# A change to a kernel

A Trainium2 kernel in Tile. Each change is traced through the code before it is run; then its result is given, and at the end why.

## The inputs

From the reference program:

~~~python
D_MODEL = 1024
BATCH = 1
SEQ = 512
DEPTH = 2
N_EVEN = (DEPTH + 1) // 2
N_ODD = DEPTH // 2
D_PLE = 256
D_FF = 4 * D_MODEL
DN_ALPHA = (2.0 * DEPTH) ** 0.25
DN_BETA = (8.0 * DEPTH) ** -0.25
LN_EPS = 1e-5
NEG = -1e30
A_HEADS = 4
A_DH = D_MODEL // 8
A_W = A_HEADS * A_DH
A_CONV = 4
A_CHUNK = 64
B_HEADS = 8
B_DH = 64
B_W = B_HEADS * B_DH
B_KV = 2
B_HPG = B_HEADS // B_KV
B_KVW = B_KV * B_DH
B_CMP_LEN = 32
B_CMP_STRIDE = 16
B_CMP_HID = 128
B_SEL_BLK = 64
B_SEL_N = 16
B_WIN = 512
B_QBLK = 64
C_HEADS = 8
C_DN = 128
C_DR = 64
C_DV = 128
C_QL = 512
C_KVL = 256
C_IDX_HEADS = 8
C_IDX_DH = 64
C_IDX_DR = 32
C_TOPK = 256
C_QBLK = 128
ROPE_BASE = 10000.0
EVEN_SIZES = (A_W, A_W, A_W, A_W, A_HEADS, A_HEADS, B_W, B_KVW, B_KVW, B_KVW, B_KVW, B_KVW, B_KVW, 3 * B_HEADS)
ODD_SIZES = (C_QL, C_KVL, C_DR, C_IDX_DH, C_IDX_HEADS)
D_MIX = D_MODEL
HG_HEADS = 4
HG_DK = 64
HG_DV = 64
HG_QK = HG_HEADS * HG_DK
HG_W = HG_HEADS * HG_DV
GD_HEADS = 4
GD_DK = 128
GD_DV = 128
def setup_inputs(seed=0):
    out = dict(first_inputs(seed))
    for name, value in second_inputs(seed + 1).items():
        if name != "x":
            out[name + "_2"] = value
    return out
def setup_inputs(seed=0):
    import zlib
    import numpy as np
    out = dict(_drawn_inputs(seed))
    spreads = {}
    factors = {'e_a_i_b': 8.0,
     'e_a_norm': 8.0,
     'e_b_cmp_pos': 8.0,
     'e_b_cmp_w1': 4.584,
     'e_b_g_b': 8.0,
     'o_q_norm': 8.0,
     'o_kv_norm': 8.0,
     'o_w_iq': 3.028,
     'o_ik_g': 8.0,
     'o_ik_b': 8.0,
     'norm_ffn1_2': 4.694,
     'norm_mix_2': 2.804,
     'hg_norm_w_2': 8.0,
     'gd_norm_w_2': 5.548,
     'rg_br_2': 8.0,
     'rg_bi_2': 5.247,
     'norm_ffn2_2': 6.059,
     'norm_final_2': 2.823}
    for name, (base, spread) in spreads.items():
        noise = np.random.default_rng([zlib.crc32(name.encode()), seed]).standard_normal(out[name].shape)
        drawn = base * np.exp(spread * noise) if base else spread * noise
        out[name] = jnp.asarray(drawn.astype(out[name].dtype))
    for name, factor in factors.items():
        out[name] = (out[name] * factor).astype(out[name].dtype)
    return out
~~~

## The kernel

This version passes the check below. Parts that the changes do not touch are left out, as marked.

~~~python
import math
from contextlib import ExitStack
import numpy as np
import concourse.bass as bass
from concourse import mybir
F32 = mybir.dt.float32
F32R = mybir.dt.float32r
I32 = mybir.dt.int32
AF = mybir.ActivationFunctionType
OP = mybir.AluOpType
AX = mybir.AxisListType
PSUM = bass.MemoryType.PSUM
T = 512
D = 1024
KD = 8
DFF1 = 4096
DFF2 = 2816
CH = 512
NCH = 1104
NCOL = 332
NROW = 168
LOOK = 3
NEG = -1e30
ALPHA = (2.0 * 2) ** 0.25
LN_EPS = 1e-5
EPS = 1e-6
C_ID, C_U, C_NEG, C_LV, C_CMA, C_CM1, C_INV = 0, 128, 256, 384, 1408, 1536, 1664
C_N = 1712
def constants():
    c = np.zeros((128, C_N), np.float32)
    i = np.arange(128)
    c[:, C_ID:C_ID + 128] = np.eye(128)
    c[:, C_U:C_U + 128] = i[:, None] <= i[None, :]
    c[:, C_NEG:C_NEG + 128] = np.where(i[None, :] > i[:, None], NEG, 0.0)
    for l in range(7):
# ... lines 36 to 42 stand in the diff
        c[:, C_CMA + 32 * q:C_CMA + 32 * q + 32] = np.where(ok, 0.0, NEG)
        c[:, C_CM1 + 32 * q:C_CM1 + 32 * q + 32] = ok
    for o, d in ((0, 64), (32, 32)):
        inv = np.float32(10000.0) ** (-np.arange(0, d, 2, dtype=np.float32) / np.float32(d))
        c[:, C_INV + o:C_INV + o + d // 2] = inv[None, :].astype(np.float32)
    return c
HT = ([("kz%d%d" % (b, g), 1) for b in range(2) for g in range(2)] + [("bq%d" % c, 1) for c in range(4)] + [("aq%d" % c, 1) for c in range(8)]
      + [("so%d" % c, 1) for c in range(4)] + [("n_p", 8), ("VA", 4)],
      [("CQHL", 8), ("TMP", 8), ("QN", 8), ("QRF", 4), ("ZI", 4)])
class Parts:
    def __init__(self, parts):
        self.parts = parts
    def __getitem__(self, i):
        return self.parts[i[1]]
class K:
    def __init__(self, tc, ap, inp):
        self.tc, self.nc, self.ap, self.inp = tc, tc.nc, ap, inp
        self.es = ExitStack()
        self.wall = np.zeros((NCH, 128, CH), np.float32)
        self.cols_a = np.zeros((128, NCOL), np.float32)
        self.rows_a = np.zeros((1, NROW), np.float32)
        self.ncol = 0
        self.nrow = 0
        self.wpos = 0
        self.wemit = 0
        self.look = LOOK
        self.wt = {}
    def pool(self, name, bufs, **k):
        return self.es.enter_context(self.tc.tile_pool(name=name, bufs=bufs, **k))
    def wfill(self, upto, pin=lambda i: i):
        nc = self.nc
        while self.wemit < min(upto, NCH):
# ... lines 75 to 80 left out
            pin(nc.vector.tensor_tensor(out=lo, in0=raw, in1=hi.bitcast(F32), op=OP.subtract))
# ... lines 82 to 96 left out
    def cols(self, v):
        v = np.asarray(v, np.float32)
        if v.ndim == 1:
            v = v.reshape(-1, 128).T if v.size % 128 == 0 else np.pad(v, (0, 128 - v.size))[:, None]
# ... lines 101 to 106 left out
    def rows(self, pool, v, name):
        v = np.asarray(v, np.float32).reshape(-1)
# ... lines 109 to 113 left out
        a = self.ap['rows']
# ... lines 115 to 120 left out
    def bank(self, tag):
        return self.p_ps[tag].tile([128, 512], F32, name="p" + tag)
# ... lines 123 to 126 left out
    def fms(self, xh, xl, ws, order=None):
        n = ws[0].shape[0] // 128
        pss = [self.dps() for _ in ws]
        order = order or list(range(n))
        for j, k in enumerate(order):
# ... lines 132 to 137 left out
        for ps in pss:
# ... lines 139 to 141 left out
    def tm(self, xh, xl, w):
        n, N = w.shape[0] // 128, w.shape[1]
        pss = [self.bank(z) for z in "ddds"]
        for k in range(n):
            wh, wl = self.w(w[k * 128:(k + 1) * 128])
            for i in range(4):
                s = slice(i * 128, i * 128 + 128)
                self.mm3(pss[i][:, :N], xh[:, k, s], xl[:, k, s], wh, wl, k == 0, k == n - 1)
        return pss
    def rowb(self, out, col):
        self.nc.tensor.matmul(out, col.to_broadcast([128, 128]), self.ID, start=True, stop=True)
# ... lines 153 to 159 left out
    def weave(self, *items):
        live = [[g, n, 0] for g, n in items]
        while live:
            live.sort(key=lambda e: e[2] / e[1])
            for e in live:
                try:
                    r = next(e[0])
                except StopIteration:
                    live.remove(e)
                    break
                if r is not False:
                    e[2] += 1
                    break
            else:
                raise RuntimeError("nothing can go on")
# ... lines 175 to 179 left out
    def conv(self, t, ps, rb, cw, half, bias=None):
# ... lines 181 to 183 left out
        if rb is None:
            nc.scalar.activation(pad[:, 4:], ps, AF.Copy, scale=half)
        else:
            nc.vector.scalar_tensor_tensor(out=pad[:, 4:], in0=ps, scalar=half, in1=rb, op0=OP.mult, op1=OP.mult)
        if bias is None:
            nc.scalar.activation(t, pad[:, 4:4 + T], AF.Copy, scale=cw[:, 3:4])
# ... lines 190 to 195 left out
        t.matmul(ps, ah, bh, start=first, stop=False)
        t.matmul(ps, ah, bl, start=False, stop=False)
        t.matmul(ps, al, bh, start=False, stop=last)
    def fm(self, xh, xl, w, tag="d"):
        ps = self.bank(tag)
        n = w.shape[0] // 128
        w = np.pad(w, ((0, 0), (0, 128 - w.shape[1])))
# ... lines 203 to 206 left out
    def split(self, hi, lo, src):
        self.nc.scalar.activation(hi, src, AF.Copy)
        self.nc.vector.tensor_tensor(out=lo, in0=src, in1=hi.bitcast(F32), op=OP.subtract)
    def tr(self, out, src, kp=128):
        self.nc.tensor.transpose(out, src, self.ID[:kp, :kp])
    def rsqrt(self, pool, v, n, name):
        nc = self.nc
        y = pool.tile([128, n], F32, name=name + "y")
        nc.vector.tensor_scalar(y.bitcast(I32), v.bitcast(I32), -0.5, float(0x5f3759df), op0=OP.mult, op1=OP.add)
# ... lines 216 to 245 left out
    def ln_begin(self, acc, alpha):
# ... lines 247 to 249 left out
        sh = self.p_x.tile([128, T], F32, name="rb")
        nc.scalar.activation(sh, pm, AF.Copy, scale=2.0)
        nc.vector.scalar_tensor_tensor(out=acc, in0=sh, scalar=-4.0, in1=acc, op0=OP.mult, op1=OP.add)
        for c in (4, 5, 6, 7, 0, 1, 2, 3):
            if c >= 4 and alpha is not None:
                nc.vector.scalar_tensor_tensor(out=X[:, c], in0=X[:, c], scalar=alpha, in1=sh, op0=OP.mult, op1=OP.subtract)
            else:
                nc.vector.tensor_tensor(out=X[:, c], in0=X[:, c], in1=sh, op=OP.subtract)
# ... lines 258 to 269 left out
    def resid_norm(self, pss, alpha, g, b, fill):
# ... lines 271 to 273 left out
        for c, ps in enumerate(pss):
            if c < 4 and alpha is not None:
# ... lines 276 to 280 left out
            elif c < 7:
# ... lines 282 to 284 left out
            elif 3 < c < 7:
# ... lines 286 to 292 left out
        sl = [slice(i * 128, (i + 1) * 128) for i in range(4)]
        def total(out, a):
            for i, s in enumerate(sl):
# ... lines 296 to 310 left out
        pin(nc.vector.scalar_tensor_tensor(out=v, in0=pv[:, 0:4], scalar=LN_EPS, in1=v, op0=OP.add, op1=OP.subtract))
# ... lines 312 to 318 left out
        sub = lambda e, c: e.tensor_tensor(out=X[:, c], in0=X[:, c], in1=nb, op=OP.subtract)
# ... lines 320 to 328 left out
        XH, XL = self.xhl()
        def mul(c):
            z = X[:, c] if c > 1 else self.p_wk.tile([128, T], F32, name="t0")
            pin(nc.vector.tensor_tensor(out=z, in0=X[:, c], in1=rb if c else pr, op=OP.mult))
            pin(nc.scalar.activation(XH[:, c], z, AF.Identity, bias=b[:, c:c + 1], scale=g[:, c:c + 1]))
            if c > 1:
                pin(nc.scalar.activation(X[:, c], z, AF.Identity, bias=b[:, c:c + 1], scale=g[:, c:c + 1]))
# ... lines 336 to 341 left out
        def low(e, c):
            i = e.tensor_tensor(out=XL[:, c], in0=X[:, c], in1=XH[:, c].bitcast(F32), op=OP.subtract)
            if e is nc.vector:
# ... lines 345 to 369 left out
    def rms_begin(self, g):
        nc, X = self.nc, self.X
        XH, XL = self.xhl()
        acc = self.p_x.tile([128, T], F32, name="acc")
        for c in range(8):
            nc.scalar.activation(XH[:, c], X[:, c], AF.Copy, scale=g[:, c:c + 1])
            nc.vector.scalar_tensor_tensor(out=XL[:, c], in0=X[:, c], scalar=g[:, c:c + 1], in1=XH[:, c].bitcast(F32), op0=OP.mult, op1=OP.subtract)
# ... lines 377 to 393 left out
    def first_layer(self, i):
# ... lines 395 to 397 left out
        with ExitStack() as es:
            pool = es.enter_context(TP("mix"))
            if i == 0:
                XH, XL = self.xhl()
# ... lines 402 to 423 left out
            if self.ap.get('stop') == "mix%d" % i:
                for c, ps in enumerate(pss):
                    nc.vector.scalar_tensor_tensor(out=self.X[:, c], in0=self.X[:, c], scalar=ALPHA, in1=ps, op0=OP.mult, op1=OP.add)
                return self.stop("mix%d" % i)
            XH, XL = self.resid_norm(pss, ALPHA, self.cols(inp['ln1_g'][i]), self.cols(inp['ln1_b'][i]), ple)
# ... lines 429 to 431 left out
            for half in range(2):
# ... lines 433 to 438 left out
                for m, ps in enumerate(self.fm_seq(XH, XL, [w1[:, o + m * 128:o + (m + 1) * 128] for m in range(16)])):
# ... lines 440 to 445 left out
                if half == 0:
                    for c, ps in enumerate(pss):
                        nc.vector.scalar_tensor_tensor(out=self.X[:, c], in0=self.X[:, c], scalar=ALPHA, in1=ps, op0=OP.mult, op1=OP.add)
            XH, XL = self.resid_norm(pss, None, self.cols(inp['ln2_g'][i]), self.cols(inp['ln2_b'][i]), ple)
            assert not left
            for m, ps in enumerate(self.fm_seq(XH, XL, split8(inp['ple_gate_w'][i]))):
# ... lines 452 to 455 left out
            if i == 0:
                XH, XL = self.xhl()
# ... lines 458 to 461 left out
    def rope(self, wk, dst, x1, x2, c, s, nh, name):
        nc = self.nc
        sh = [128, nh, x1.shape[-1]]
        cb, sb = c[:, None, :].to_broadcast(sh), s[:, None, :].to_broadcast(sh)
        a, b = wk.tile(sh, F32, name=name + "a"), wk.tile(sh, F32, name=name + "b")
# ... lines 467 to 469 left out
        nc.vector.tensor_tensor(out=dst[:, :, 0:h], in0=a, in1=b, op=OP.subtract)
        a, b = wk.tile(sh, F32, name=name + "a"), wk.tile(sh, F32, name=name + "b")
# ... lines 472 to 474 left out
    def rope_tables(self, mp, wk):
        nc = self.nc
        pi32 = wk.tile([128, 4], I32, name="rt_p")
# ... lines 478 to 487 left out
        c2 = float(np.float32(np.round((two_pi - c1) * 2 ** 21) / 2 ** 21))
        c3 = float(np.float32(two_pi - c1 - c2))
        magic = 12582912.0
        for name, q, sh in (("cos", 0.25, math.pi / 2), ("sin", 0.0, 0.0)):
# ... lines 492 to 494 left out
            nc.vector.tensor_scalar(k, k, magic, None, op0=OP.subtract)
# ... lines 496 to 499 left out
            if sh:
                nc.vector.tensor_scalar(r, r, sh, None, op0=OP.add)
# ... lines 502 to 505 left out
    def ffn(self, i, n):
        nc, inp = self.nc, self.inp
        with ExitStack() as es:
# ... lines 509 to 517 left out
            for j, ps in enumerate(self.fm_seq(XH, XL, ws)):
# ... lines 519 to 533 left out
    def sum_sq(self, m):
        nc = self.nc
        if m == 0:
# ... lines 537 to 539 left out
            nc.scalar.activation(self.X[:, 0], self.X[:, 0], AF.Copy, scale=self.g[:, 0:1])
# ... lines 541 to 543 left out
        nc.scalar.activation(self.X[:, m], self.X[:, m], AF.Copy, scale=self.g[:, m:m + 1])
        if m < 7:
            nc.gpsimd.tensor_tensor(out=self.acc, in0=self.acc, in1=self.sq7, op=OP.add)
    def softplus(self, wk, x, out, n, name):
# ... lines 548 to 550 left out
        nc.scalar.activation(t, t, AF.Exp, scale=-1.0)
# ... lines 552 to 554 left out
        nc.vector.scalar_tensor_tensor(out=d, in0=u, scalar=-1.0, in1=t, op0=OP.add, op1=OP.subtract)
# ... lines 556 to 559 left out
        nc.vector.tensor_tensor(out=u, in0=u, in1=d, op=OP.subtract)
        nc.vector.scalar_tensor_tensor(out=out, in0=x, scalar=0.0, in1=u, op0=OP.max, op1=OP.add)
    def final(self):
        nc, X = self.nc, self.X
        pc = self.mps()
        for i in range(4):
            s = slice(i * 128, (i + 1) * 128)
# ... lines 567 to 573 left out
        for i in range(4):
            for b in range(2):
# ... lines 576 to 581 left out
                else:
                    nc.scalar.activation(o, pt, AF.Copy, scale=y[:, i:i + 1])
                (nc.scalar if n % 2 else nc.sync).dma_start(out=self.ap['out'][i * 128:(i + 1) * 128, b * 512:(b + 1) * 512], in_=o)
                n += 1
    def even_mixer(self, mp, XH, XL):
        nc, inp = self.nc, self.inp
        w = inp['e_w_in'][0]
        o_q, o_k, o_v, o_o, o_i, o_f, o_bq, o_kc, o_vc, o_ks, o_vs, o_kw, o_vw, o_g = np.cumsum(
# ... lines 590 to 609 left out
        with ExitStack() as es:
            c1 = es.enter_context(self.tc.tile_pool(name="ec1", bufs=1, reuse_waits="tile"))
            bg_r = self.rows(c1, inp['e_b_g_b'][0], "bg_r")
            ib, fb = self.cols(inp['e_a_i_b'][0]), self.cols(inp['e_a_f_b'][0])
            U2 = []
            p3 = self.fms(XH, XL, [cut(o, 128) for o in (o_kc, o_vc, o_ks)])
# ... lines 616 to 618 left out
            selected(0, p3[2])
            for j in range(2):
                ps = p3[j]
# ... lines 622 to 635 left out
            pss = self.tm(XH, XL, np.concatenate([cut(o_vs, 128), cut(o_vw, 128), cut(o_g, 24), cut(o_i, 4), cut(o_f, 4)], 1))
# ... lines 637 to 641 left out
            nc.scalar.activation(GT, GT, AF.Tanh, scale=0.5)
            nc.vector.tensor_scalar(GT, GT, 0.5, 0.5, op0=OP.mult, op1=OP.add)
            for j in range(2):
# ... lines 645 to 656 left out
                for g in range(2):
                    gs = slice(g * 64, g * 64 + 64)
# ... lines 659 to 674 left out
            nc.scalar.activation(ta, ta, AF.Exp, scale=-1.0)
            nc.scalar.activation(ta, ta, AF.Ln, bias=1.0)
            nc.vector.scalar_tensor_tensor(out=fr, in0=fr, scalar=0.0, in1=ta, op0=OP.min, op1=OP.subtract)
            nc.vector.tensor_tensor_scan(tb, fr, Z4, 0.0, op0=OP.add, op1=OP.add)
            nc.vector.tensor_tensor(out=ms, in0=ms, in1=tb, op=OP.subtract)
            nc.vector.tensor_tensor_scan(ta, ms, Z4, 0.0, op0=OP.max, op1=OP.max)
            nc.vector.scalar_tensor_tensor(out=tb, in0=tb, scalar=-1.0, in1=ta, op0=OP.mult, op1=OP.subtract)
            pc = self.bank("s")
            for i in range(4):
                qs = slice(i * 128, (i + 1) * 128)
# ... lines 685 to 688 left out
            nc.scalar.activation(fcol.rearrange("p a b -> p (a b)"), pc[:, 16:32], AF.Exp)
            nc.vector.tensor_scalar(rcol.rearrange("p a b -> p (a b)"), pc[:, 32:48], -1.0, None, op0=OP.mult)
            selected(1, self.fm(XH, XL, cut(o_kw, 128)))
            for c in range(4):
                ps = self.fm(XH, XL, np.concatenate([cut(o_bq + c * 64, 64), cut(o_bq + (c + 4) * 64, 64)], 1))
                nc.scalar.activation(BQ[c], ps, AF.Copy, scale=64 ** -0.5)
# ... lines 695 to 700 left out
        SO = [mp.tile([128, T], F32, name="so%d" % m) for m in range(4)]
        done = set()
        ngc = self.cols(inp['e_a_norm'][0])
        def dense():
            for h in range(4):
# ... lines 706 to 711 left out
                nc.scalar.activation(SO[h], ps, AF.Tanh, scale=0.5)
                done.add(h)
                yield
        with ExitStack() as es:
            wk = es.enter_context(self.tc.tile_pool(name="ewk", bufs=2, reuse_waits="tile"))
            self.weave((dense(), 17), (self.nsa(wk, mp, BQ, BH, K0, KZ, VSW, GT, KC, VC, NG, RES), 128),
                       (self.mlstm(wk, done, QK, VA, rcol, mcol, fcol, U, SO, ngc, RES), 35))
# ... lines 719 to 728 left out
    def mlstm(self, wk, done, QK, VA, rcol, mcol, fcol, U, SO, ngc, RES):
        nc = self.nc
        for h in range(4):
# ... lines 732 to 739 left out
            ST = wk.tile([128, 10, 128], F32, name="ml_s")
            off = [0, 4, 7, 9]
            for s in range(4):
                n = T - 128 * s
                st = ST[:, off[s]:off[s] + 4 - s].rearrange("p a b -> p (a b)")
# ... lines 745 to 749 left out
                nc.scalar.activation(W[:, :n], W[:, :n], AF.Exp)
# ... lines 751 to 757 left out
            for p in range(2):
                po = self.bank("t")
                for t in (2 * p, 2 * p + 1):
                    o = 256 * (t % 2)
                    for s in range(t + 1):
                        nc.tensor.matmul(po[:, o:o + 129], ST[:, off[s] + t - s], VA[:, s, h], start=s == 0, stop=s == t)
                ts = slice(2 * p, 2 * p + 2)
# ... lines 765 to 769 left out
                for t in (2 * p, 2 * p + 1):
                    o = 256 * (t % 2)
                    nc.scalar.activation(hc[:, t], po[:, o:o + 128], AF.Copy, scale=den[:, t:t + 1])
# ... lines 773 to 781 left out
            for t in range(4):
                nc.vector.tensor_scalar(hc[:, t], hc[:, t], mv[:, t, 0:1], y[:, t:t + 1], op0=OP.subtract, op1=OP.mult)
                self.tr(pt[:, t * 128:(t + 1) * 128], hc[:, t])
            nc.scalar.activation(RES[:, h], pt, AF.Copy, scale=ngc[:, h:h + 1])
            nc.vector.scalar_tensor_tensor(out=RES[:, h], in0=SO[h], scalar=1.0, in1=RES[:, h], op0=OP.add, op1=OP.mult)
            yield
    def nsa(self, wk, mp, BQ, BH, K0, KZ, VSW, GT, KC, VC, NG, RES):
# ... lines 789 to 795 left out
        def cmp_scores(i):
            qs = slice(i * 128, i * 128 + 128)
# ... lines 798 to 802 left out
            nc.vector.tensor_tensor(out=E, in0=pc[:, :256].rearrange("p (h m) -> p h m", h=8),
                                    in1=CMA[:, None, i * 32:i * 32 + 32].to_broadcast(S8), op=OP.add)
            mx = wk.tile([128, 8], F32, name="n_mx")
            nc.vector.tensor_reduce(out=mx, in_=E, axis=AX.X, op=OP.max)
            nc.vector.tensor_tensor(out=E, in0=E, in1=mx[:, :, None].to_broadcast(S8), op=OP.subtract)
            nc.scalar.activation(E, E, AF.Exp)
# ... lines 809 to 812 left out
            nc.gpsimd.tensor_tensor(out=E, in0=E, in1=CM1[:, None, i * 32:i * 32 + 32].to_broadcast(S8), op=OP.mult)
            nc.gpsimd.tensor_tensor(out=E, in0=E, in1=mx[:, :, None].to_broadcast(S8), op=OP.mult)
            return E
        def cmp_pv(i, E):
            po[i] = self.bank("o")
            for g in range(2):
# ... lines 819 to 823 left out
                o = slice(g * 64, g * 64 + 64)
                nc.tensor.matmul(po[i][o], VC[:, o], et, start=True, stop=False)
        def pv(u):
# ... lines 827 to 839 left out
            if b == 1 and g == 1:
                qs = slice(i * 128, i * 128 + 128)
                nc.scalar.activation(RES[:, 4:8, qs], po.pop(i).rearrange("p (c q) -> p c q", c=4), AF.Copy)
        n_unit = 0
        for i in range(4):
            qs = slice(i * 128, i * 128 + 128)
# ... lines 846 to 848 left out
            for b in range(2):
                for g in range(2):
# ... lines 851 to 853 left out
                    for c in range(4):
                        h = g * 4 + c
                        pS = self.bank("s")
                        gs = slice(g * 64, g * 64 + 64)
# ... lines 858 to 867 left out
                        nc.scalar.activation(Pt[:, :n], pS[:, :n], AF.Exp, bias=nm, accum_out=sm)
# ... lines 869 to 881 left out
    def odd_mixer_in(self, mp, wk, w, XH, XL):
# ... lines 883 to 898 left out
        ig = self.rows(mp, inp['o_ik_g'][0], "ig_r")
        ibr = self.rows(mp, inp['o_ik_b'][0], "ib_r")
# ... lines 901 to 903 left out
        def normed(src, n, vo, dim, gain, H, L):
# ... lines 905 to 907 left out
            for c in range(n):
# ... lines 909 to 911 left out
                nc.scalar.activation(H[:, c], pt, AF.Copy, scale=gain[:, c:c + 1])
                nc.vector.scalar_tensor_tensor(out=L[:, c], in0=pt, scalar=gain[:, c:c + 1], in1=H[:, c].bitcast(F32), op0=OP.mult, op1=OP.subtract)
        pA = self.tm(XH, XL, w[:, :512])
        for i in range(4):
            nc.scalar.activation(TMP[:, i], pA[i], AF.Copy)
            j = self.p_wk.tile([128, T], F32, name="t0")
            nc.scalar.activation(j, TMP[:, i], AF.Square, scale=512 ** -0.5, accum_out=vq[:, i:i + 1])
# ... lines 919 to 921 left out
        for i in range(4):
            nc.scalar.activation(CK[:, i], pB[i][:, :392], AF.Copy)
            j = self.p_wk.tile([128, T], F32, name="t0")
            nc.scalar.activation(j[:, :256], CK[:, i, :256], AF.Square, scale=1.0 / 16, accum_out=vq[:, 4 + i:5 + i])
# ... lines 926 to 956 left out
        for i in range(4):
            t = wk.tile([128, 64], F32, name="o_ik")
            nc.vector.tensor_scalar(t, CK[:, i, 320:384], mv[:, i, 0:1], yk[:, i:i + 1], op0=OP.subtract, op1=OP.mult)
# ... lines 960 to 972 left out
        for b in range(2):
            r = slice(b * 64, b * 64 + 64)
# ... lines 975 to 1006 left out
        def index():
            isc = {}
            def scores(i):
                n = 128 * (i + 1)
                isc[i] = mp.tile([128, n], F32, name="isc%d" % i)
                for h in range(8):
# ... lines 1013 to 1016 left out
                    nc.scalar.activation(r, r, AF.Copy, scale=WI[:, i, h:h + 1])
# ... lines 1018 to 1021 left out
            def top(i):
# ... lines 1023 to 1029 left out
                nc.vector.tensor_scalar(BM[i], rep, 1.0, 1e30, op0=OP.subtract, op1=OP.mult)
# ... lines 1031 to 1034 left out
        def attend():
# ... lines 1036 to 1038 left out
            sc = 192 ** -0.5
# ... lines 1040 to 1042 left out
            def pv(i, h, slot):
# ... lines 1044 to 1055 left out
                if hh == 3:
                    qs = slice(i * 128, (i + 1) * 128)
                    p3 = po.rearrange("p (a b) -> p a b", a=4)
                    self.split(Y[0][:, h - 3:h + 1, qs], Y[1][:, h - 3:h + 1, qs], p3)
            for i in range(4):
# ... lines 1061 to 1063 left out
                qs = slice(i * 128, (i + 1) * 128)
                for h in range(8):
# ... lines 1066 to 1076 left out
                    nc.vector.tensor_scalar(nm, nm, sc, None, op0=OP.mult)
# ... lines 1078 to 1081 left out
                    nc.scalar.activation(Pt[:, :n], pS[:, :n], AF.Exp, bias=nm, scale=sc, accum_out=sm)
                    nc.vector.reciprocal(sm, sm)
                    nc.scalar.activation(Pt[:, :n], Pt[:, :n], AF.Copy, scale=sm)
# ... lines 1085 to 1094 left out
                pv(*u)
        self.weave((queries(), 13), (index(), 65), (attend(), 32))
        return Y[0], Y[1], inp['o_w_out'][0], None
    def hybrid(self, l):
        nc, inp = self.nc, self.inp
        w = inp['w_in_2'][l]
        cs = np.cumsum([0, 256, 256, 256, 256, 512, 512, 512, 512, 4, 4, 256, 256])
        HQ, HF, HI, HG, GQ, GK, GV, GZ, GB, GA, RX, RG = [int(c) for c in cs[:12]]
        cut = lambda o, n: w[:, o:o + n]
        W = [128, 4, 128]
        with ExitStack() as es:
            mp = es.enter_context(self.tc.tile_pool(name="hyb%d" % l, bufs=1, reuse_waits="tile"))
            XH, XL, y, rb = self.rms_begin(self.cols(inp['norm_mix_2'][l]))
            U = self.cst(mp, C_U, 128, "U")
            LV = mp.tile([128, 8, 128], F32, name="LV")
            nc.sync.dma_start(out=LV.rearrange("p a b -> p (a b)"), in_=self.ap['cst'][:, C_LV:C_LV + 1024])
            RES = [mp.tile([128, T], F32, name="res%d" % j) for j in range(2)]
            gp = es.enter_context(self.tc.tile_pool(name="gdp%d" % l, bufs=1, reuse_waits="tile"))
            hp = es.enter_context(self.tc.tile_pool(name="hgp%d" % l, bufs=1, reuse_waits="tile"))
            wk = es.enter_context(self.tc.tile_pool(name="hwk%d" % l, bufs=2, reuse_waits="tile"))
            V = hp.tile([128, 4, 256], F32, name="h_v")
            ba = hp.tile([128, 4, 8], F32, name="ba")
            pss = self.tm(XH, XL, np.concatenate([cut(HI, 256), cut(GB, 4), cut(GA, 4)], 1))
            for i in range(4):
                nc.scalar.activation(V[:, i], pss[i][:, :256], AF.Copy, scale=y[:, i:i + 1])
                nc.vector.tensor_scalar(ba[:, i], pss[i][:, 256:264], y[:, i:i + 1], None, op0=OP.mult)
            gd = self.gd_gates(gp, hp, l, ba, U)
            hg = self.hg_project(hp, l, cut, XH, XL, rb, HQ, HF, HG)
            hgen = self.hg(hp, wk, l, hg + (V,), LV)
            def half(n):
                for _ in range(n):
# ... lines 1126 to 1132 stand in the diff
            wo = inp['w_out_2'][l]
            ya, yb = hp.tile([128, 2, T], F32R, name="r_tt"), hp.tile([128, 2, T], F32R, name="r_gt")
            pre = []
            for src, hi, lo in ((hg[3][0], yb[:, 0], lambda: yb[:, 1]), (RES[0], ya[:, 0], lambda: hp.tile([128, T], F32R, name="h_g0")),
                                (RES[1], ya[:, 1], lambda: mp.tile([128, T], F32R, name="res0"))):
                nc.scalar.activation(hi, src, AF.Copy)
                lo = lo()
                nc.vector.tensor_tensor(out=lo, in0=src, in1=hi.bitcast(F32), op=OP.subtract)
                pre.append((hi, lo))
            def early():
                for m in range(8):
                    ps = self.dps()
                    for j, k in enumerate((0, 6, 7)):
                        wh, wl = self.w(wo[k * 128:(k + 1) * 128, m * 128:(m + 1) * 128])
                        self.mm3(ps, wh, wl, pre[j][0], pre[j][1], j == 0, j == 2)
                    nc.vector.tensor_tensor(out=self.X[:, m], in0=ps, in1=self.X[:, m], op=OP.add)
                    yield
# ... lines 1150 to 1156 stand in the diff
            for h in range(4):
                self.split(YH[:, 1 + h], YL[:, 1 + h], gd['Z'][h])
            for m, ps in enumerate(self.fm_seq(YH, YL, [wo[128:768, m * 128:(m + 1) * 128] for m in range(8)])):
                nc.vector.tensor_tensor(out=self.X[:, m], in0=ps, in1=self.X[:, m], op=OP.add)
        return self.stop("hyb%d" % l)
    def gd_gates(self, gp, hp, l, ba, U):
        nc, inp = self.nc, self.inp
        g = {}
        dtr = self.rows(hp, inp['gd_dt_bias_2'][l], "dtr")
        alr = self.rows(hp, inp['gd_a_log_2'][l], "alr")
        f = lambda a: a.rearrange("p a b -> p (a b)")
        c4 = lambda n: gp.tile([128, 4, 4], F32, name="g_" + n)
        g['bt'], g['gl'], g['cum'], g['ec'], g['rq'] = [c4(n) for n in ("bt", "gl", "cum", "ec", "rq")]
        nc.scalar.activation(g['bt'], ba[:, :, 0:4], AF.Sigmoid)
        ax = hp.tile([128, 16], F32, name="g_ax")
        a3 = ax.rearrange("p (a b) -> p a b", a=4)
        nc.vector.tensor_tensor(out=a3, in0=ba[:, :, 4:8], in1=dtr[:, None, :].to_broadcast([128, 4, 4]), op=OP.add)
        sp = hp.tile([128, 16], F32, name="g_spo")
        self.softplus(hp, ax, sp, 16, "g_sp")
        nc.scalar.activation(alr, alr, AF.Exp)
        nc.vector.scalar_tensor_tensor(out=g['gl'], in0=sp.rearrange("p (a b) -> p a b", a=4), scalar=-1.0, in1=alr[:, None, :].to_broadcast([128, 4, 4]), op0=OP.mult, op1=OP.mult)
        pc = self.bank("t")
        nc.tensor.matmul(pc[:, :16], U, f(g['gl']), start=True, stop=True)
        nc.vector.tensor_copy(out=f(g['cum']), in_=pc[:, :16])
        nc.scalar.activation(g['ec'], g['cum'], AF.Exp)
        for n in ("Q", "KF", "KT", "VB"):
            g[n] = gp.tile([128, 4, T], F32, name="g_" + n)
        g['Z'] = [gp.tile([128, T], F32, name="g_z%d" % h) for h in range(4)]
        return g
    def gd_project(self, gp, wk, l, cut, XH, XL, rb, offs, g):
        nc, inp = self.nc, self.inp
# ... lines 1188 to 1196 left out
        def post(kind, h, t, sq):
# ... lines 1198 to 1209 left out
            if kind == "Q":
# ... lines 1211 to 1222 left out
        DL = {"KF": 3, "Q": 3, "V": 2}
        for h in range(4):
            for kind, o in (("KF", GK), ("Q", GQ), ("V", GV)):
# ... lines 1226 to 1228 left out
                t = g[kind][:, h] if kind != "V" else wk.tile([128, T], F32, name="h_e")
# ... lines 1230 to 1242 left out
    def gd(self, hp, wk, g, U, LV, nwc):
        nc = self.nc
        W = [128, 4, 128]
        bank = lambda t: self.bank(t).rearrange("p (h t) -> p h t", h=4)
        col = lambda a: a[:, :, None].to_broadcast(W)
        row = lambda a: a[:, None, :].to_broadcast(W)
# ... lines 1249 to 1255 left out
        cs = [slice(c * 128, (c + 1) * 128) for c in range(4)]
        for c in range(4):
            bt, cum = g['bt'][:, c], g['cum'][:, c]
            pc, pk, pq = bank("s"), bank("t"), bank("d")
            for h in range(4):
                nc.tensor.matmul(pc[:, h], g['gl'][:, c, h:h + 1].to_broadcast([128, 128]), U, start=True, stop=True)
# ... lines 1262 to 1264 left out
            for h in range(4):
                nc.tensor.matmul(pq[:, h], g['KF'][:, h, cs[c]], g['Q'][:, h, cs[c]], start=True, stop=True)
            dT = hp.tile(W, F32, name="g_dT")
            for h in range(4):
                nc.scalar.activation(dT[:, h], pc[:, h], AF.Relu, scale=-1.0, bias=cum[:, h:h + 1])
            nc.scalar.activation(dT, dT, AF.Exp, scale=-1.0)
            nc.vector.tensor_tensor(out=lc[:, c, 0], in0=pc[:, :, 127], in1=cum, op=OP.subtract)
            nc.vector.tensor_copy(out=lc[:, c, 1], in_=pc[:, :, 127])
            nc.scalar.activation(lc[:, c], lc[:, c], AF.Exp)
            if c:
                E = hp.tile(W, F32, name="g_E")
                nc.scalar.activation(E, pc, AF.Exp)
# ... lines 1277 to 1280 left out
            if c:
                nc.gpsimd.tensor_tensor(out=g['Q'][:, :, cs[c]], in0=g['Q'][:, :, cs[c]], in1=E, op=OP.mult)
            B = wk.tile(W, F32, name="g_B")
            nc.vector.tensor_tensor(out=B, in0=AT[c], in1=row(LV[:, 0]), op=OP.mult)
            nc.vector.tensor_tensor(out=Yt[c], in0=row(self.ID), in1=B, op=OP.subtract)
# ... lines 1286 to 1290 left out
        for lv in range(1, 7):
            m = 1 << lv
# ... lines 1293 to 1295 left out
            def second(c):
                z = zs[c]
                if lv < 6:
# ... lines 1299 to 1301 left out
                    nc.vector.tensor_tensor(out=part(Xt[c], 0), in0=part(Xt[c], 0), in1=part(px, 0), op=OP.subtract)
# ... lines 1303 to 1305 left out
                nc.vector.tensor_tensor(out=part(Yt[c], 1), in0=part(Yt[c], 1), in1=part(py, 1), op=OP.subtract)
            for c in range(4):
                B = wk.tile(W, F32, name="g_B")
                (nc.vector if c % 2 else nc.gpsimd).tensor_tensor(out=B, in0=AT[c], in1=row(LV[:, lv]), op=OP.mult)
# ... lines 1310 to 1345 left out
        for c in range(4):
            vn = Xt[c]
            if c:
                pv = bank("s")
                for h in range(4):
                    nc.tensor.matmul(pv[:, h], AT[c][:, h], S[:, h], start=True, stop=True)
                nc.vector.tensor_tensor(out=vn, in0=vn, in1=pv, op=OP.subtract)
            Sn = S
            if c < 3:
                pS = bank("t")
                for h in range(4):
                    nc.tensor.matmul(pS[:, h], g['KT'][:, h, cs[c]], vn[:, h], start=True, stop=True)
                Sn = wk.tile(W, F32, name="g_S")
                if c:
                    for h in range(4):
                        nc.vector.scalar_tensor_tensor(out=Sn[:, h], in0=S[:, h], scalar=lc[:, c, 1, h:h + 1], in1=pS[:, h], op0=OP.mult, op1=OP.add)
                else:
                    nc.scalar.activation(Sn, pS, AF.Copy)
            po = bank("d")
            for h in range(4):
                if c:
                    nc.tensor.matmul(po[:, h], g['Q'][:, h, cs[c]], S[:, h], start=True, stop=False)
                nc.tensor.matmul(po[:, h], sT[c][:, h], vn[:, h], start=c == 0, stop=True)
            S = Sn
            o = g['VB'][:, :, cs[c]]
            nc.vector.tensor_tensor(out=o, in0=po, in1=col(g['rq'][:, c]), op=OP.mult)
            sq = hp.tile(W, F32, name="g_dT")
            nc.scalar.activation(sq, o, AF.Square, scale=128 ** -0.5)
            sc = ss[:, c]
            nc.vector.tensor_reduce(out=sc, in_=sq, axis=AX.X, op=OP.add)
            nc.vector.tensor_scalar(sc, sc, EPS, None, op0=OP.add)
            yo = self.rsqrt(wk, sc, 4, "g_yo")
            nc.vector.tensor_tensor(out=o, in0=o, in1=col(yo), op=OP.mult)
            if c:
                out(c - 1)
            yield
# ... lines 1382 to 1388 stand in the diff
            a, b = self.cols(inp['hg_lb_2'][0]), self.cols(inp['hg_lb_2'][1])
            lb = hp.tile([128, 2], F32, name="h_lb")
            nc.vector.tensor_tensor(out=lb, in0=b, in1=a, op=OP.subtract)
            nc.scalar.activation(lb, lb, AF.Sigmoid)
            om = hp.tile([128, 2], F32, name="h_om")
            nc.vector.tensor_scalar(om, lb, -1.0, 1.0, op0=OP.mult, op1=OP.add)
        Q, KK, CU, G = [], [], [], []
        for c in range(2):
            ps = self.fm(XH, XL, cut(HF + c * 128, 128))
            x = hp.tile([128, T], F32, name="h_c%d" % c)
            nc.vector.tensor_tensor(out=x, in0=ps, in1=rb, op=OP.mult)
            nc.scalar.activation(x, x, AF.Sigmoid)
            if l == 1:
                nc.vector.tensor_scalar(x, x, om[:, c:c + 1], lb[:, c:c + 1], op0=OP.mult, op1=OP.add)
            k = hp.tile([128, T], F32, name="h_k%d" % c)
            nc.vector.tensor_scalar(k, x, -1.0, 1.0, op0=OP.mult, op1=OP.add)
            nc.vector.tensor_scalar(x, x, 2.0 ** -64, None, op0=OP.max)
            KK.append(k)
            CU.append(x)
        for c in range(2):
            lf = self.p_wk.tile([128, T], F32, name="t0")
            nc.scalar.activation(lf, CU[c], AF.Ln)
            nc.vector.tensor_tensor_scan(CU[c], RM.rearrange("p a b -> p (a b)"), lf, 0.0, op0=OP.mult, op1=OP.add)
        for o, out, n in ((HQ, Q, "q"), (HG, G, "g")):
            for c in range(2):
                ps = self.fm(XH, XL, cut(o + c * 128, 128))
                q = hp.tile([128, T], F32, name="h_%s%d" % (n, c))
                nc.vector.scalar_tensor_tensor(out=q, in0=ps, scalar=0.5, in1=rb, op0=OP.mult, op1=OP.mult)
                self.silu(q)
                out.append(q)
        return Q, KK, CU, G
    def hg(self, hp, wk, l, g, LV):
        nc = self.nc
        Q, KK, CU, G, V = g
        sc = 64 ** -0.5
# ... lines 1424 to 1471 stand in the diff
            e = wk.tile([128, T], F32, name="h_e")
            nc.vector.tensor_tensor(out=e.rearrange("p (a b) -> p a b", a=4), in0=tot.to_broadcast([128, 4, 128]), in1=cu3, op=OP.subtract)
            nc.scalar.activation(e, e, AF.Exp)
            ka = wk.tile([128, T], F32, name="h_kk")
            nc.gpsimd.tensor_tensor(out=ka, in0=KK[c], in1=e, op=OP.mult)
            et = wk.tile([128, 4], F32, name="h_et")
            nc.scalar.activation(et, tot.rearrange("p a b -> p (a b)"), AF.Exp)
            kb = wk.tile([128, 128], F32, name="h_kb")
            nc.vector.tensor_scalar(kb, ka[:, 0:128], et[:, 1:2], None, op0=OP.mult)
            e = wk.tile([128, T], F32, name="h_e")
            nc.scalar.activation(e, CU[c], AF.Exp)
            z = qz(e)
            nc.vector.tensor_copy(out=z[:, 0:128], in_=z[:, 384:512])
            nc.vector.tensor_scalar(z[:, 384:512], z[:, 384:512], et[:, 2:3], None, op0=OP.mult)
            yield
            for b in range(2):
                r = rows[b]
                p1, p2 = self.bank("o"), self.bank("d")
                nc.tensor.matmul(p1[:, 0:128], ka[r, 0:128], z[r, 128:256], start=True, stop=True)
                nc.tensor.matmul(p1[:, 128:384], kb[r], z[r, 256:512], start=True, stop=True)
                nc.tensor.matmul(p2[:, 0:256], ka[r, 128:256], z[r, 256:512], start=True, stop=True)
                nc.tensor.matmul(p2[:, 256:384], ka[r, 256:384], z[r, 0:128], start=True, stop=True)
                nc.scalar.activation(SO[b][:, 0:3].rearrange("p a b -> p (a b)"), p1[:, 0:384], AF.Copy)
                nc.scalar.activation(SO[b][:, 3:6].rearrange("p a b -> p (a b)"), p2[:, 0:384], AF.Copy)
            yield
            po = self.bank("o")
            for t in range(4):
                for b in range(2):
# ... lines 1500 to 1506 stand in the diff
            nc.scalar.activation(O.rearrange("p a b -> p (a b)"), po, AF.Copy)
            sq = wk.tile([128, 8, 64], F32, name="h_e")
            nc.gpsimd.tensor_tensor(out=sq, in0=O, in1=O, op=OP.mult)
            ss = wk.tile([128, 8], F32, name="h_ss")
            nc.vector.tensor_reduce(out=ss, in_=sq, axis=AX.X, op=OP.add)
            nc.vector.tensor_scalar(ss, ss, 1.0 / 64, EPS, op0=OP.mult, op1=OP.add)
            yo = self.rsqrt(wk, ss, 8, "h_yo")
            nc.gpsimd.tensor_tensor(out=O, in0=O, in1=yo[:, :, None].to_broadcast([128, 8, 64]), op=OP.mult)
            yield
            pt = self.bank("t")
            for t in range(4):
                self.tr(pt[:, t * 128:(t + 1) * 128], O[:, 2 * t:2 * t + 2].rearrange("p h d -> p (h d)"))
            nc.vector.scalar_tensor_tensor(out=G[c], in0=pt, scalar=nwc, in1=G[c], op0=OP.mult, op1=OP.mult)
            yield
    def rg(self, hp, wk, l, cut, XH, XL, rb, offs, gd, res):
        nc, inp = self.nc, self.inp
        RX, RG, GZ = offs
        WB = hp.tile([128, 2, 2, 128], F32, name="g_dT")
        nc.sync.dma_start(out=WB, in_=self.ap['rgw'][l])
        lam = self.cols(inp['rg_lambda_2'][l])
        nl = hp.tile([128, 2], F32, name="r_nl")
        nc.vector.tensor_scalar(nl, lam, -1.0, None, op0=OP.mult)
        spl = hp.tile([128, 2], F32, name="r_spl")
        self.softplus(hp, nl, spl, 2, "r_sp")
        s8 = hp.tile([128, 2], F32, name="r_s8")
        nc.vector.tensor_scalar(s8, spl, 8.0, None, op0=OP.mult)
        n8 = hp.tile([128, 2], F32, name="r_n8")
        nc.vector.tensor_scalar(n8, spl, -8.0, None, op0=OP.mult)
        cw, cb = inp['rg_conv_w_2'][l], self.cols(inp['rg_conv_b_2'][l])
        br, bi = self.cols(inp['rg_br_2'][l]), self.cols(inp['rg_bi_2'][l])
        TT = hp.tile([128, 2, T], F32, name="r_tt")
# ... lines 1538 to 1542 left out
        def gates(c):
# ... lines 1544 to 1552 left out
            nc.scalar.activation(TT[:, c], r, AF.Tanh, scale=s8[:, c:c + 1])
# ... lines 1554 to 1571 left out
        for c in range(2):
            nc.scalar.activation(A[c], A[c], AF.Exp, scale=n8[:, c:c + 1])
# ... lines 1574 to 1607 left out
def layout(inp):
    x = np.asarray(inp['x'], np.float32).reshape(T, D)
    p = np.asarray(inp['p'], np.float32).reshape(2, T, 256)
    fmaj = lambda a: np.ascontiguousarray(a.T.reshape(a.shape[1] // 128, 128, T).transpose(1, 0, 2))
    d = {'xT': fmaj(x), 'pT': np.stack([fmaj(p[0]), fmaj(p[1])]), 'cst': constants()}
    w1 = np.asarray(inp['e_b_cmp_w1'])[0]
    d['cw1'] = np.ascontiguousarray(w1.reshape(2, 16, 128, 128).transpose(0, 2, 1, 3))
    d['cw2'] = np.ascontiguousarray(np.asarray(inp['e_b_cmp_w2'])[0])
    rgw = np.zeros((2, 128, 2, 2, 128), np.float32)
    for l in range(2):
        for j, n in enumerate(('rg_wr_2', 'rg_wi_2')):
            for b in range(4):
                o = 64 * (b % 2)
                rgw[l, o:o + 64, b // 2, j, o:o + 64] = np.asarray(inp[n])[l, b]
    d['rgw'] = rgw
    d['pos'] = np.ascontiguousarray(np.asarray(inp['positions']).reshape(4, 128).T.astype(np.int32))
    return d
def build(nc, tile_mod, inp, stop=None, skip=False):
    inp = {k: np.asarray(v) for k, v in inp.items()}
# ... lines 1627 to 1630 left out
    shapes['rows'] = ((1, NROW), F32)
# ... lines 1632 to 1638 left out
    arrays.update(wall=k.wall, cols=k.cols_a, rows=k.rows_a)
    return {"in_%s_dram" % n: a for n, a in arrays.items()}, k
def kernel(**inputs):
# ... lines 1642 to 1645 left out
    arrays, _ = build(nc, _tile, inputs)
    r = _run(nc, [arrays], core_ids=[0])
    return r.results[0]["out_0_dram"].reshape(1, T, D)
~~~

## The check

Each version is built for the chip and then run in the instruction-level simulator with its race detector on. The run must end, and the outputs must be finite and agree with the reference within bounds. A version can fail by a data race, a semaphore race, a deadlock, NaN or inf, wrong values, a read of memory that it has not written, or a refusal by the build. The simulator fills memory that was never written with NaN and refuses most reads of bytes that still belong to an earlier tile. Tile gives a tile its slot at its first write; tiles of one tag take their slots in the order in which the code first writes them, while other ready work may be reordered; a deadlock over slots is found when the kernel is built. The race detector takes semaphore waits and drains, with what follows from them, as order. Queue order serves between TensorE's matmuls and transposes, except in the row-tile case below; on another engine it does not order a compute instruction's write after an earlier compute instruction's read, whatever the distance. It also counts as data races, when nothing orders them, two engines on one PSUM bank and 32-partition quadrant, reads included; two matmuls from different row tiles of one tiling mode into one bank and quadrant; and two Pool instructions in which different Q7 cores both read or both write the same 16 partitions, the cores being counted from each operand's start partition. A wait on an engine's compute instruction covers its earlier compute instructions. Most reads of SBUF or PSUM bytes last written under another tensor's name are refused, padding included.

## Change 1, to the kernel above

~~~diff
--- before.py
+++ after.py
@@ -36,7 +36,7 @@
         m = 1 << l
         same = (i[:, None] // (2 * m)) == (i[None, :] // (2 * m))
         c[:, C_LV + 128 * l:C_LV + 128 * l + 128] = same & ((i[:, None] // m) % 2 == 0) & ((i[None, :] // m) % 2 == 1)
-    c[:, C_LV + 896:C_LV + 1024] = np.eye(128)
+    c[:, C_LV + 896:C_LV + 1024] = (i[:, None] // 4 == i[None, :] // 4) & (i[:, None] <= i[None, :])
     for q in range(4):
         ok = np.zeros((128, 32), bool)
         ok[:, :31] = (np.arange(31)[None, :] * 16 + 31) <= (q * 128 + i)[:, None]
@@ -1126,7 +1126,7 @@
                     yield next(hgen)
             take = lambda gen, n: (next(gen) for _ in range(n))
             gproj = self.gd_project(gp, wk, l, cut, XH, XL, rb, (GQ, GK, GV), gd)
-            self.weave((take(gproj, 12), 12), (take(hgen, 20), 20))
+            self.weave((take(gproj, 12), 12), (take(hgen, 16), 16))
             rg = self.rg(hp, wk, l, cut, XH, XL, rb, (RX, RG, GZ), gd, RES)
             for it in (rg, gproj, rg, gproj, hgen, rg, gproj, rg, gproj, rg, rg, rg, rg):
                 next(it, None)
@@ -1150,7 +1150,7 @@
             nwc = self.cols(inp['gd_norm_w_2'][l])
             g, e = self.gd(hp, wk, gd, U, LV, nwc), early()
             self.weave((take(g, 8), 8), (take(hgen, 3), 5), (take(e, 4), 4))
-            self.weave((take(g, 34), 34), (take(hgen, 14), 14))
+            self.weave((take(g, 34), 34), (take(hgen, 10), 10))
             self.weave((g, 5), (e, 4), (hgen, 5))
             YH, YL = self.xhl()
             self.split(YH[:, 0], YL[:, 0], hg[3][1])
@@ -1382,7 +1382,7 @@
         out(3)
     def hg_project(self, hp, l, cut, XH, XL, rb, HQ, HF, HG):
         nc, inp = self.nc, self.inp
-        RM = hp.tile([128, 4, 128], F32, name="h_rm")
+        RM = hp.tile([128, T], F32, name="h_rm").rearrange("p (a b) -> p a b", a=4)
         nc.gpsimd.memset(RM, 1.0)
         nc.gpsimd.memset(RM[:, :, 0:1], 0.0)
         if l == 1:
@@ -1424,48 +1424,66 @@
         nwc = self.cols(np.tile(self.inp['hg_norm_w_2'][l], 2))
         rows = [slice(0, 64), slice(64, 128)]
         off = {(0, 1): 0, (0, 2): 1, (0, 3): 2, (1, 2): 3, (1, 3): 4, (2, 3): 5}
+        ST = hp.tile([128, 8, 128], F32, name="h_st")
+        nc.gpsimd.memset(ST, 0.0)
+        KP = [hp.tile([128, T], F32, name=n) for n in ("h_rm", "h_kp")]
+        for t in KP:
+            nc.gpsimd.memset(t, 0.0)
         for c in range(2):
-            ST = [hp.tile([128, 4, 128], F32, name="h_st%d" % b) for b in range(2)]
             SO = [hp.tile([128, 6, 128], F32, name="h_so%d" % b) for b in range(2)]
             def qz(e):
                 z = wk.tile([128, T], F32, name="h_z")
-                if e is None:
-                    nc.vector.tensor_scalar(z, Q[c], sc, None, op0=OP.mult)
+                nc.vector.scalar_tensor_tensor(out=z, in0=Q[c], scalar=sc, in1=e, op0=OP.mult, op1=OP.mult)
+                return z
+            c4 = CU[c].rearrange("p (n j) -> p n j", j=4)
+            mid = wk.tile([128, 128], F32, name="h_kb")
+            nc.gpsimd.tensor_tensor(out=mid, in0=c4[:, :, 0], in1=c4[:, :, 3], op=OP.add)
+            e, ei = wk.tile([128, T], F32, name="h_e"), wk.tile([128, T], F32, name="h_kk")
+            nc.vector.scalar_tensor_tensor(out=e.rearrange("p (n j) -> p n j", j=4), in0=mid[:, :, None].to_broadcast([128, 128, 4]), scalar=0.5, in1=c4,
+                                           op0=OP.mult, op1=OP.subtract)
+            nc.scalar.activation(ei, e, AF.Exp)
+            nc.scalar.activation(e, e, AF.Exp, scale=-1.0)
+            z = qz(e)
+            nc.gpsimd.tensor_tensor(out=ei, in0=KK[c], in1=ei, op=OP.mult)
+            yield
+            for b in range(2):
+                r = rows[b]
+                ps = self.bank("d")
+                for i in range(4):
+                    s = slice(i * 128, (i + 1) * 128)
+                    nc.tensor.matmul(ps[:, s], ei[r, s], z[r, s], start=True, stop=True)
+                nc.vector.copy_predicated(ST[:, 4 * b:4 * b + 4], LV[:, 7, None, :].to_broadcast([128, 4, 128]).bitcast(I32), ps.rearrange("p (a b) -> p a b", a=4))
+            yield
+            for lv in range(6, 1, -1):
+                m = 1 << lv
+                e = wk.tile([128, T], F32, name="h_e")
+                halves = lambda a: a.rearrange("p (n s m) -> p n s m", s=2, m=m)
+                cv, ev = halves(CU[c]), halves(e)
+                mid = cv[:, :, 0, m - 1:m].to_broadcast([128, T // (2 * m), m])
+                nc.gpsimd.tensor_tensor(out=ev[:, :, 1], in0=cv[:, :, 1], in1=mid, op=OP.subtract)
+                nc.gpsimd.tensor_tensor(out=ev[:, :, 0], in0=mid, in1=cv[:, :, 0], op=OP.subtract)
+                nc.scalar.activation(e, e, AF.Exp)
+                z = wk.tile([128, T], F32, name="h_z")
+                nc.vector.scalar_tensor_tensor(out=z[:, :256].rearrange("p (n m) -> p n m", m=m), in0=halves(Q[c])[:, :, 1], scalar=sc, in1=ev[:, :, 1], op0=OP.mult, op1=OP.mult)
+                kk = KP[lv % 2]
+                kd = kk[:, :256].rearrange("p (n m) -> p n m", m=m) if lv >= 5 else halves(kk)[:, :, 0]
+                nc.gpsimd.tensor_tensor(out=kd, in0=halves(KK[c])[:, :, 0], in1=ev[:, :, 0], op=OP.mult)
+                yield
+                M = 64 if lv >= 5 else 128
+                ps = self.bank("d")
+                for b in range(2):
+                    for i in range(4):
+                        o = b * 256 + i * 64
+                        nc.tensor.matmul(ps[:M, o:o + 64], kk[rows[b], i * M:(i + 1) * M], z[rows[b], i * 64:(i + 1) * 64], start=True, stop=True)
+                if lv >= 5:
+                    p3 = ps.rearrange("p (a b) -> p a b", a=8)
+                    for j in range(64 // m):
+                        o = j * 2 * m
+                        nc.scalar.activation(ST[o:o + m, :, o + m:o + 2 * m], p3[j * m:(j + 1) * m, :, j * m:(j + 1) * m], AF.Copy)
                 else:
-                    nc.vector.scalar_tensor_tensor(out=z, in0=Q[c], scalar=sc, in1=e, op0=OP.mult, op1=OP.mult)
-                return z
-            for lv in range(7, -1, -1):
-                if lv == 7:
-                    z, kk = qz(None), KK[c]
-                else:
-                    m = 1 << lv
-                    e = wk.tile([128, T], F32, name="h_e")
-                    cv = CU[c].rearrange("p (n s m) -> p n s m", s=2, m=m)
-                    ev = e.rearrange("p (n s m) -> p n s m", s=2, m=m)
-                    mid = cv[:, :, 0, m - 1:m].to_broadcast([128, T // (2 * m), m])
-                    nc.gpsimd.tensor_tensor(out=ev[:, :, 1], in0=cv[:, :, 1], in1=mid, op=OP.subtract)
-                    nc.gpsimd.tensor_tensor(out=ev[:, :, 0], in0=mid, in1=cv[:, :, 0], op=OP.subtract)
-                    nc.scalar.activation(e, e, AF.Exp)
-                    z = qz(e)
-                    kk = wk.tile([128, T], F32, name="h_kk")
-                    nc.gpsimd.tensor_tensor(out=kk, in0=KK[c], in1=e, op=OP.mult)
-                yield
-                for b in range(2):
-                    r = rows[b]
-                    ps = self.bank("d")
-                    for i in range(4):
-                        s = slice(i * 128, (i + 1) * 128)
-                        nc.tensor.matmul(ps[:, s], kk[r, s], z[r, s], start=True, stop=True)
-                    p3 = ps.rearrange("p (a b) -> p a b", a=4)
-                    mk = LV[:, lv, None, :].to_broadcast([128, 4, 128])
-                    if lv == 7:
-                        nc.vector.tensor_tensor(out=ST[b], in0=p3, in1=mk, op=OP.mult)
-                    elif lv >= 5:
-                        m = 1 << lv
-                        for o in range(0, 128, 2 * m):
-                            nc.scalar.activation(ST[b][o:o + m, :, o + m:o + 2 * m], p3[o:o + m, :, o + m:o + 2 * m], AF.Copy)
-                    else:
-                        nc.vector.copy_predicated(ST[b], mk.bitcast(I32), p3)
+                    sh = [128, 8, 64 // m, m]
+                    mk = LV[:, lv].rearrange("p (n s m) -> p n s m", s=2, m=m)[:, None, :, 1].to_broadcast(sh)
+                    nc.vector.copy_predicated(ST.rearrange("p a (n s m) -> p a n s m", s=2, m=m)[:, :, :, 1], mk.bitcast(I32), ps.rearrange("p (a n m) -> p a n m", a=8, m=m))
                 yield
             cu3 = CU[c].rearrange("p (a b) -> p a b", a=4)
             tot = cu3[:, :, 127:128]
@@ -1500,7 +1518,7 @@
                     o = t * 128 + b * 64
                     hs = slice((2 * c + b) * 64, (2 * c + b) * 64 + 64)
                     for s in range(t + 1):
-                        a = ST[b][:, t] if s == t else SO[b][:, off[s, t]]
+                        a = ST[:, 4 * b + t] if s == t else SO[b][:, off[s, t]]
                         nc.tensor.matmul(po[:, o:o + 64], a, V[:, s, hs], start=s == 0, stop=s == t)
             yield
             O = hp.tile([128, 8, 64], F32, name="h_O")
~~~

### Trace

1. Hunks in order.
- `constants`: mask `LV[:, 7]` becomes "same 4-block and row ≤ column".
- First `weave`: `take(hgen, 20)` becomes 16.
- Third `weave`: `take(hgen, 14)` becomes 10.
- `RM`: allocated as `[128, T]` under "h_rm", viewed as 4×128.
- `hg`: one `ST` `[128, 8, 128]` and two `KP` tiles ("h_rm", "h_kp"), all zeroed on GpSimd; a 4-block stage using tags h_kb, h_e, h_kk, h_z and bank "d"; levels 6..2 with packed `z`, one "d" bank per level; PSUM read by ScalarE (lv ≥ 5) or `copy_predicated`.
- Output loop: `ST[:, 4 * b + t]`.

2. Yield counts. Old, per c: 8 levels × 2 = 16, plus 5 tail yields = 21. New: 2 + 5 × 2 = 12, plus 5 = 17. Old takes: 20 + 1 + 3 + 14 = 38 of 42. New: 16 + 1 + 3 + 10 = 30 of 34. After 17 yields, the single `hgen` in the `rg` list, c = 0 is finished, so `G[0]` is final before `pre` reads `hg[3][0]`. Four yields remain for the last `weave`, as before. `next` never runs out inside `take`.

3. Tag "h_rm". The pool `hp` has `bufs=1`. `KP[0]` needs the slot of `RM`, whose last readers are the two `tensor_tensor_scan` calls in `hg_project`. Those are traced before the first `next(hgen)` and depend on nothing in `hg`. The slot frees, and `memset(t, 0.0)` writes all of it under the new tile before any read. Both shapes are `[128, T]`.

4. Rotating tags in `wk`, 2 slots. `mid` (h_kb) is last read by the `scalar_tensor_tensor` into `e`, before the first `yield`. `e` is last read by `qz(e)`, also before the `yield`, so `gd_project`'s h_e tile is not starved. `ei` and `z` are released by the matmuls of the next step. In the level loop `z[:, :256]` is written and the matmul reads columns `i * 64:(i + 1) * 64`, at most 255. No unwritten column is read.

5. Overflow in the 4-block stage. `e = 0.5*(c0 + c3) - c_j`. Each step of log decay is at least ln 2^-64 = −44.4, from the `max` with `2.0 ** -64`. Three steps span at most 133, so |e| ≤ 66.5 and exp ≤ 7.9e28, finite in fp32. In the matmul, a key and query from different 4-blocks, or a key after its query, give exponents up to 133, which exceeds 88.7. That needs extreme gates for several steps in a row, on pre-activations scaled by `norm_mix_2` × 2.8. The weight scale is in the input code left out. Such entries would be masked by `copy_predicated`, which copies only where the mask is set. Within the mask the exponent is (mid − c_k) + (c_q − mid) = c_q − c_k ≤ 0, the required decay.

6. Zero state of `ST`. The old lv 7 product wrote all of `ST[b]`. Now the memset gives zeros, and each c overwrites the same masked positions: 4-blocks, then levels 6..2. Pairs k < q outside one 4-block differ at bit 2 or higher, so levels 2..6 cover them. The lower triangle stays 0 for both c. The writes for c = 1 follow the reads of c = 0 through Tile's tracking of the one tile.

7. Contents of `KP` across levels and c. `KP[0]` serves lv 6, 4, 2; `KP[1]` serves lv 5, 3.
- lv 6 writes columns 0..255 and reads 0..255 (M = 64).
- lv 4 writes the even 16-halves and reads all 512 columns. Odd halves hold lv 6 data or zeros.
- All stale values are finite, k times exp of a non-positive number.
- A stale column of `kk` yields only its own output row, a key in an odd half. `LV[:, lv]` has `(i // m) % 2 == 0` on rows, so those rows are masked out.

The stale data does no harm.

8. Packing. lv 6: packed column n·64 + j is token n·128 + j for keys and n·128 + 64 + j for queries, so i = n. The copy is `ST[0:64, :, 64:128]` from `p3[0:64, :, 0:64]`, with a = 4b + i matching `o = b * 256 + i * 64`. lv 5: chunk i holds n = 2i, 2i+1. j = 0 copies `p3[0:32, :, 0:32]` to `ST[0:32, :, 32:64]`. j = 1 copies `p3[32:64, :, 32:64]` to `ST[64:96, :, 96:128]`, with starts 32 and 64 on quadrant boundaries; the Trainium skill does not say whether ScalarE may shift partitions this way. lv 4: `sh = [128, 8, 4, 16]`, with three free dimensions on every operand. The indices are right.

9. PSUM banks in the 4-block stage. `ps = self.bank("d")` stands inside `for b`, so each row tile gets its own tile, as in the old code.

10. PSUM banks in the level loop. Here `ps = self.bank("d")` stands before `for b in range(2)`. With `rows = [slice(0, 64), slice(64, 128)]`:
- lv 6, b = 0, i = 0..3: operands on partitions 0–63, outputs `ps[:64, 0:64]` … `ps[:64, 192:256]`.
- b = 1, i = 0: operands on partitions 64–127, output `ps[:64, 256:320]`.
- lv 4, M = 128: b = 0 writes `ps[:128, 0:256]`, b = 1 writes `ps[:128, 256:512]`.

The Trainium skill, TensorE: Matmul & The Clock Gate, takes the row tile from where the operands start in SBUF, so b = 0 is row 0 and b = 1 is row 64. Both have K = 64 and the same M, one tiling mode. Both write one bank, quadrants 0–1 at lv 6.

Does anything order matmul (b = 0, i = 3) before (b = 1, i = 0)? The outputs are disjoint columns. All eight read `kk` and `z`, written before the `yield`, so the waits they need are met at the first matmul. No instruction of another engine lies between them. Two TensorE instructions get queue order only from Tile, and the check excludes queue order across row tiles. The Trainium skill, PSUM — Partial Sum Buffer, states that different row tiles cannot access one bank at the same time and that software must synchronise them; disjoint columns do not avoid the collision. The old code took a fresh bank per b, and that separation went with the removed block. The pair is unordered at layer 0, c = 0, lv 6, and at every later level.

11. Remaining places. The consecutive GpSimd instructions use operands starting at partition 0 on 128 partitions, so each core keeps its own partitions. SBUF grows by one 2 KiB tile ("h_kp"); `ST` stays 4 KiB; the total cannot be formed.

12. Weighing. The step 10 conflict is fixed by the loop structure and occurs on every schedule, at the first level of the first `hg` call. A build refusal of the partition-shifted copy, the 4-dimensional predicate or the extra 2 KiB would come earlier, but no printed line shows one. Overflow in step 5 is possible only with extreme gates. The forecast is a data race from two row tiles writing one PSUM bank and quadrant.

Verdict before the run: it fails with a data race (chance of passing: 7 in 100).

### Result

The version failed with a data race.

~~~text
PsumBankConflict: PSUM bank conflict (core 0): PE WRITE(pd_15794) and the earlier PE WRITE(pd_15794) both use PSUM bank 1, partitions 0-31, and nothing orders them: the earlier instruction is PE instruction #7981 and engine PE is only synchronized with PE instructions through #7932. PSUM collision: two Tensor Engine matmuls from different row tiles (stationary operands at SBUF partitions 0 and 64, tiling mode 64x64) write the same PSUM bank quadrant (partitions 0-63 and 0-63) without ordering. The PE array runs different row tiles of one tiling mode concurrently; on trn2 this is NRT error 1004 (PSUM_COLLISION) at 4 or more fp32 columns per matmul and silently wrong sums at 1-2 columns.
Prior Instruction I-15798 :  PE Matmult out=[dt.float32@pd_15794_set+192:[[512, 64], [1, 64]]] in=[dt.float32@h_z_15743_set+192:[[512, 64], [1, 64]], dt.float32@h_rm_15662_set+192:[[512, 64], [1, 64]]] start_tensor_calc=True stop_tensor_calc=True tile_size=(64, 64) tile_position=(0, 0) 
Current Instruction I-15799 :  PE Matmult out=[dt.float32@pd_15794_set+256:[[512, 64], [1, 64]]] in=[dt.float32@h_z_15743_set+32768:[[512, 64], [1, 64]], dt.float32@h_rm_15662_set+32768:[[512, 64], [1, 64]]] start_tensor_calc=True stop_tensor_calc=True tile_size=(64, 64) tile_position=(64, 0) 
~~~

## Trying a fix

Step 10 found it: I-15798 (b = 0, i = 3, row tile 0) and I-15799 (b = 1, i = 0, row tile 64) both write bank 1 through pd_15794. Each b needs its own bank and its own copies, as in the 4-block stage.

~~~diff
--- before.py
+++ after.py
@@ -1471,18 +1471,18 @@
                 yield
                 M = 64 if lv >= 5 else 128
-                ps = self.bank("d")
                 for b in range(2):
+                    ps = self.bank("d")
                     for i in range(4):
-                        o = b * 256 + i * 64
+                        o = i * 64
                         nc.tensor.matmul(ps[:M, o:o + 64], kk[rows[b], i * M:(i + 1) * M], z[rows[b], i * 64:(i + 1) * 64], start=True, stop=True)
-                if lv >= 5:
-                    p3 = ps.rearrange("p (a b) -> p a b", a=8)
-                    for j in range(64 // m):
-                        o = j * 2 * m
-                        nc.scalar.activation(ST[o:o + m, :, o + m:o + 2 * m], p3[j * m:(j + 1) * m, :, j * m:(j + 1) * m], AF.Copy)
-                else:
-                    sh = [128, 8, 64 // m, m]
-                    mk = LV[:, lv].rearrange("p (n s m) -> p n s m", s=2, m=m)[:, None, :, 1].to_broadcast(sh)
-                    nc.vector.copy_predicated(ST.rearrange("p a (n s m) -> p a n s m", s=2, m=m)[:, :, :, 1], mk.bitcast(I32), ps.rearrange("p (a n m) -> p a n m", a=8, m=m))
+                    if lv >= 5:
+                        p3 = ps[:, :256].rearrange("p (a b) -> p a b", a=4)
+                        for j in range(64 // m):
+                            o = j * 2 * m
+                            nc.scalar.activation(ST[o:o + m, 4 * b:4 * b + 4, o + m:o + 2 * m], p3[j * m:(j + 1) * m, :, j * m:(j + 1) * m], AF.Copy)
+                    else:
+                        sh = [128, 4, 64 // m, m]
+                        mk = LV[:, lv].rearrange("p (n s m) -> p n s m", s=2, m=m)[:, None, :, 1].to_broadcast(sh)
+                        nc.vector.copy_predicated(ST[:, 4 * b:4 * b + 4].rearrange("p a (n s m) -> p a n s m", s=2, m=m)[:, :, :, 1], mk.bitcast(I32), ps[:, :256].rearrange("p (a n m) -> p a n m", a=4, m=m))
                 yield
             cu3 = CU[c].rearrange("p (a b) -> p a b", a=4)
~~~

Each bank now receives one row tile, and a reused bank waits for its copies, which waited for the matmuls. Two "d" banks per level match the old code, each emptied before the `yield`, so a slot deadlock is unlikely. SBUF is unchanged from a version that built. Still unproven are the partition-shifted copy at lv 5, the 4-dimensional predicate and masked overflow in the 4-block stage. These weigh less than the cure. Chance of passing: 83 in 100.

The patched version passed the check.

The run confirms the cause and that the build takes the split copies; the patched version was not run on a chip. The patch cures the fault: each half of `rows` gets its own PSUM tile. A bank for each b is one cure and not the only one: an order between the two row tiles, such as a wait for the last matmul of b = 0 before the first of b = 1, would also meet the rule. It gives up the change's single bank per level and its copies covering both halves. Packed `z` and `kk`, the 4-block stage and the joint `ST` stay. The 4-block stage and the `p1`, `p2` tail already take their banks inside the b loop.

## Why change 1 failed

The deciding rule is in the message and in the PSUM page that step 10 names: different row tiles must not access one bank at the same time, and software must synchronise them.

A chip would be harmed too: each matmul writes 64 fp32 columns, above the 4 at which that page reports error 1004.

The trace in hindsight. Step 10 decided it: it named the pair b = 0, i = 3 and b = 1, i = 0 at lv 6, in one bank with queue order only. The build accepted the partition-shifted copy, the predicate operands and the extra "h_kp" tile, which settles the refusal doubt of step 12; the chip's handling of the shifted copy is not run. The patched version keeps the 4-block stage, the write to `kd` and the M-wide read of `kk`, and its values passed. That agrees with the conclusion of step 7, and with step 5 as far as the inputs of this check go. One sentence of step 7 is false for c = 1: at lv 4 the odd halves from column 256 on also hold what lv 2 of c = 0 left in `KP[0]`. Those values are finite too, and their rows are masked out. Step 5 rested on left-out input code, step 4 in part on the left-out body of `gd_project`. The message does not print c or the layer.

To carry over. When a change packs matmul outputs into one PSUM bank, compare the start partitions of their operands. Matmuls of one tiling mode from different row tiles that write the same bank and quadrant need an order that is more than queue order, or a bank each, even with disjoint columns.
